# A change to a kernel

A Trainium2 kernel in Tile for eight cores. Each change is traced through the code before it is run; then its result is given, and at the end why.

## The inputs

From the reference program:

~~~python
D_MODEL = 1024
BATCH = 1
SEQ = 2048
DEPTH = 2
GRID_W = 64
CTX_LEN = 256
N_MIXERS = 2
N_A = (DEPTH + 1) // 2
N_B = DEPTH // 2
N_HEADS = 8
NOPE_DIM = 128
ROPE_DIM = 64
V_DIM = 128
Q_LORA = 384
KV_LORA = 256
ATTN_W = N_HEADS * V_DIM
MLA_IN = Q_LORA + KV_LORA + ROPE_DIM + ATTN_W
ROPE_BASE = 10000.0
Q_BLOCK = 128
CONV_W = D_MODEL
CONV_K = 31
CONV_PAD = CONV_K // 2
EPS = 1e-6
kernel_name = "hybrid_mla_conformer_prefix_dit"
_drawn_inputs = setup_float32
def setup_float32(seed: int = 0) -> dict:
    key = jax.random.key(0)
    ks = iter(jax.random.split(key, 32))
    f32 = jnp.float32
    def nrm(shape, scale):
        return jax.random.normal(next(ks), shape, f32) * scale
    d = D_MODEL
    return {
        "x": nrm((BATCH, SEQ, d), 1.0),
        "c": nrm((BATCH, d), 1.0),
        "ctx": nrm((BATCH, CTX_LEN, d), 1.0),
        "c_ctx": nrm((d,), 1.0),
        "w_mod": nrm((DEPTH, d, 3 * d), 0.3 * d ** -0.5),
        "b_mod": nrm((DEPTH, 3 * d), 0.01),
        "g_pre": 1.0 + nrm((DEPTH, d), 0.02),
        "g_post": 1.0 + nrm((DEPTH, d), 0.02),
        "mla_w_in": nrm((N_A, d, MLA_IN), d ** -0.5),
        "mla_g_q": 1.0 + nrm((N_A, Q_LORA), 0.02),
        "mla_w_uq": nrm((N_A, Q_LORA, N_HEADS * (NOPE_DIM + ROPE_DIM)), Q_LORA ** -0.5),
        "mla_g_kv": 1.0 + nrm((N_A, KV_LORA), 0.02),
        "mla_w_ukv": nrm((N_A, KV_LORA, N_HEADS * (NOPE_DIM + V_DIM)), KV_LORA ** -0.5),
        "mla_w_o": nrm((N_A, ATTN_W, d), ATTN_W ** -0.5),
        "cv_w_in": nrm((N_B, d, 3 * CONV_W), d ** -0.5),
        "cv_w_dw": nrm((N_B, CONV_K, 1, CONV_W), CONV_K ** -0.5),
        "cv_b_dw": nrm((N_B, CONV_W), 0.01),
        "cv_g_ln": 1.0 + nrm((N_B, CONV_W), 0.02),
        "cv_b_ln": nrm((N_B, CONV_W), 0.01),
        "cv_w_o": nrm((N_B, CONV_W, d), CONV_W ** -0.5),
    }
def setup_float32(seed=0):
    import zlib
    import numpy as np
    out = dict(_drawn_inputs(seed))
    spreads = {}
    factors = {'ctx': 5.01,
     'c_ctx': 3.106,
     'b_mod': 3.262,
     'g_pre': 8.0,
     'g_post': 8.0,
     'mla_g_q': 8.0,
     'mla_g_kv': 8.0,
     'cv_b_dw': 46.778,
     'cv_g_ln': 35.909,
     'cv_b_ln': 64.0}
    for name, (base, spread) in spreads.items():
        noise = np.random.default_rng([zlib.crc32(name.encode()), seed]).standard_normal(out[name].shape)
        drawn = base * np.exp(spread * noise) if base else spread * noise
        out[name] = __import__('jax').numpy.asarray(drawn.astype(out[name].dtype))
    for name, factor in factors.items():
        out[name] = (out[name] * factor).astype(out[name].dtype)
    return out
def setup_inputs():
    return {k: jnp.asarray(v).astype(jnp.bfloat16) for k, v in setup_float32(0).items()}
~~~

## The kernel

This version passes the check below. Parts that the changes do not touch are left out, as marked.

~~~python
import math
import numpy as np
import concourse.bass as bass
from concourse import mybir
ACT = mybir.ActivationFunctionType
ALU = mybir.AluOpType
AX = mybir.AxisListType
BF = mybir.dt.bfloat16
F16 = mybir.dt.float16
F32 = mybir.dt.float32
CORES = ("core_a", "core_b", "hbm")
GROUPS = [list(range(8))]
EPS = 1e-6
NT = 320
def input_shard_spec():
    return {
        "ctx": (None, CORES, None),
        "w_mod": (None, None, CORES),
        "b_mod": (None, CORES),
        "mla_w_uq": (None, None, CORES),
        "mla_w_ukv": (None, None, CORES),
    }
def _rope_tables():
    half = 32
    freqs = (1.0 / (10000.0 ** (np.arange(0, half, 2, dtype=np.float32) / half))).astype(np.float32)
    t = np.arange(2048)
    rows = (t // 64).astype(np.float32)
    cols = (t % 64).astype(np.float32)
    ar = rows[None, :] * freqs[:, None]
    ac = cols[None, :] * freqs[:, None]
    cos = np.concatenate([np.cos(ar), np.cos(ar), np.cos(ac), np.cos(ac)], 0)
    sin = np.concatenate([-np.sin(ar), np.sin(ar), -np.sin(ac), np.sin(ac)], 0)
    return np.concatenate([cos, sin], 0).astype(np.float16)
def kernel(tc, ins, outs):
    nc = tc.nc
    tq_np = _rope_tables()
    tk_np = np.zeros((8, 128, 288), np.float16)
    for r in range(8):
        tk_np[r, :, 0:256] = tq_np[:, 256 * r:256 * r + 256]
        tk_np[r, 0:64, 256:288] = 1.0
    mask_np = np.ones((8, 128, 32), np.float16)
    mask_np[0, :, 0:16] = 0.0
    mask_np[7, :, 16:32] = 0.0
    e_np = (np.arange(128)[:, None] % 64 == np.arange(128)[None, :] % 64).astype(np.float16)
    i32_np = (np.arange(128)[:, None] % 32 == np.arange(32)[None, :]).astype(np.float16)
    eye_np = np.eye(128, dtype=np.float16)
    tq_d = nc.inline_tensor(tq_np, name="ropeq")
    tk_d = nc.inline_tensor(tk_np, name="ropek")
    mask_d = nc.inline_tensor(mask_np, name="halomask")
    e_d = nc.inline_tensor(e_np, name="foldmat")
    i32_d = nc.inline_tensor(i32_np, name="eyestack")
    eye_d = nc.inline_tensor(eye_np, name="eye16")
    u_dram = nc.dram_tensor("u_scratch", [1024, 288], F16, kind="Internal")
    wd_dram = nc.dram_tensor("wd_scratch", [1024, 32], BF, kind="Internal")
    pool_cm = tc.sbuf_pool(name="sb", bufs=1)
    psum_cm = tc.psum_pool(name="ps", bufs=1)
    with pool_cm as sb, psum_cm as ps:
        cur = [0]
        def alloc(shape, dt, name, at=None):
            n = mybir.dt.size(dt)
            for s in shape[1:]:
                n *= s
            n = (n + 31) // 32 * 32
            if at is None:
                off = cur[0]
                cur[0] += n
            else:
                off = at[0]
                at[0] += n
            return sb.tile(shape, dt, name=name, offset=off)
        banks = [ps.tile([128, 512], F32, name=f"bank{i}") for i in range(8)]
        ident = alloc([128, 128], F16, "ident")
        identb = alloc([128, 128], BF, "identb")
        ones = alloc([128, 128], BF, "ones")
        emat = alloc([128, 128], F16, "emat")
        i32m = alloc([128, 32], F16, "i32m")
# ... lines 77 to 81 left out
        msend0 = alloc([128, 6], F32, "msend0")
        msend1 = alloc([128, 4], F32, "msend1")
        coef = alloc([128, 64], F32, "coef")
        gp1 = alloc([1, 1024], BF, "gp1")
        gg1bc = alloc([128, 1024], F16, "gg1bc")
        xT = alloc([128, 8, NT], BF, "xT")
        sg = alloc([128, 8, 288], F16, "sg")
        wo = alloc([128, 8, 1024], BF, "wo")
        cwo = alloc([128, 8, 1024], BF, "cwo")
        wc = alloc([128, 256, 32], F16, "wc")
        osend = alloc([128, 8, 288], F16, "osend")
        ot = alloc([128, 8, 288], F16, "ot")
        small = alloc([128, 64], F32, "small")
        r1 = [cur[0]]
        win = alloc([128, 8, 1728], BF, "win", r1)
        wm0 = alloc([128, 8, 384], BF, "wm0", r1)
        wm1 = alloc([128, 8, 384], BF, "wm1", r1)
        wkr = alloc([128, 8, 128], BF, "wkr", r1)
        r1_end = r1[0]
        r1b = [cur[0]]
        cwin = alloc([128, 8, 3072], BF, "cwin", r1b)
        r1_end = max(r1_end, r1b[0])
        r2_start = r1_end
        r2 = [r2_start]
        kvall = alloc([128, 3, 8, 288], F16, "kvall", r2)
        cqall = alloc([128, 3, 8, 256], F16, "cqall", r2)
        r2f = [r2[0]]
        xin = alloc([128, 3, 1024], BF, "xin", r2f)
        vrow = alloc([56, 128], BF, "vrow", r2f)
        xn = alloc([128, 3, 1024], F16, "xn", r2f)
        h = alloc([128, 8, NT], F16, "h", r2f)
        cvec = alloc([128, 2, 8], BF, "cvec", r2f)
        csil = alloc([128, 8, 2], F16, "csil", r2f)
        csig = alloc([128, 2, 8], F32, "csig", r2f)
        bmt = alloc([1, 2, 384], BF, "bmt", r2f)
        rs0 = alloc([128, NT], F16, "rs0", r2f)
        lnt = alloc([128, NT], F32, "lnt", r2f)
        lsq = alloc([128, 5, 288], BF, "lsq", r2f)
        rsq = alloc([128, 2, 288], F16, "rsq", r2f)
        kvsend = alloc([128, 3, 288], F16, "kvsend", r2f)
        cqsend = alloc([128, 3, 256], F16, "cqsend", r2f)
        tk = alloc([128, 288], F16, "tk", r2f)
        abk = alloc([128, 288], F16, "abk", r2f)
        gsig = alloc([128, 2, 288], F16, "gsig", r2f)
        wd = alloc([32, 1024], BF, "wd", r2f)
        wdT = alloc([128, 8, 32], BF, "wdT", r2f)
        wv = alloc([128, 8, 4, 8], BF, "wv", r2f)
        r2a = [r2f[0]]
        uq = alloc([128, 3, 256], BF, "uq", r2a)
        ukv = alloc([128, 2, 256], BF, "ukv", r2a)
        qn = alloc([128, 2048], F16, "qn", r2a)
        qr = alloc([128, 2048], F16, "qr", r2a)
        kn = alloc([128, 2304], F16, "kn", r2a)
        v = alloc([128, 18, 129], F16, "v", r2a)
        r2b = [r2[0]]
        tq = alloc([128, 2048], F16, "tq", r2a)
        ab = alloc([128, 512], F16, "ab", r2b)
        pt_ = [alloc([128, 2304], F16, f"p{i}", r2b) for i in range(2)]
        ptr = [alloc([128, 18, 128], F16, f"ptr{i}", r2b) for i in range(3)]
        on = [alloc([128, 128], F16, f"on{i}", r2b) for i in range(2)]
        mx = [alloc([128, 8], F32, f"mx{i}", r2b) for i in range(4)]
        r2c = [r2_start]
        og = alloc([128, 8, 288], F16, "og", r2c)
        yg = alloc([128, 8, 288], F16, "yg", r2c)
        ysq = alloc([128, 8, 288], BF, "ysq", r2c)
        x1 = alloc([128, 8, 288], F16, "x1", r2c)
        h1 = alloc([128, 8, 288], F16, "h1", r2c)
        rsy = alloc([128, 288], F16, "rsy", r2c)
        rs1 = alloc([128, 288], F16, "rs1", r2c)
# ... lines 151 to 166 left out
        outsb = alloc([128, 2, 1024], BF, "outsb", r2c)
        r2d = [r1[0] * 0 + cur[0]]
        every = alloc([128, 8, 2, 1024], BF, "every", r2d)
        E_ = mybir.EngineType
        order_cm = tc.manual_schedule(engines={E_.PE, E_.DVE, E_.Activation, E_.SP, E_.Pool})
        with order_cm:
            pid = nc.sync.partition_id()
            xd = ins["x"][0]
            nc.sync.dma_start(out=xin[:, 0, :], in_=xd[bass.ds(pid * 256, 128), :])
            nc.sync.dma_start(out=xin[:, 1, :], in_=xd[bass.ds(pid * 256 + 128, 128), :])
            nc.scalar.dma_start(out=cvec[:, 0, :], in_=ins["c"][0].rearrange("(p k) -> p k", p=128))
            nc.scalar.dma_start(out=cvec[:, 1, :], in_=ins["c_ctx"].rearrange("(p k) -> p k", p=128))
            nc.scalar.dma_start(out=xin[32:64, 2, :], in_=ins["ctx"][0])
            nc.sync.dma_start(out=xin[0:16, 2, :], in_=xd[bass.ds((pid * 256 + 2032) % 2048, 16), :])
            nc.sync.dma_start(out=xin[16:32, 2, :], in_=xd[bass.ds((pid * 256 + 256) % 2048, 16), :])
            nc.scalar.dma_start(out=wm0[:], in_=ins["w_mod"][0].rearrange("(p k) n -> p k n", p=128))
            nc.scalar.dma_start(out=ident[:], in_=eye_d[:, :])
            nc.scalar.dma_start(out=bmt[:], in_=ins["b_mod"][:, :].unsqueeze(0))
            nc.vector.memset(ones[:], 1.0)
            nc.vector.memset(eps[:], EPS)
            nc.vector.memset(small[:, 0:3], 1024.0)
            nc.gpsimd.memset(v[:, :, 128:129], 1.0)
            nc.gpsimd.memset(wdT[:], 0.0)
            nc.gpsimd.memset(osend[:, 0, 0:16], 0.0)
            nc.gpsimd.memset(osend[:, 7, 16:32], 0.0)
            w = ins["mla_w_in"][0].rearrange("(k p) n -> p k n", p=128)
            nc.sync.dma_start(out=vrow[0:8, :], in_=ins["g_pre"][0].rearrange("(k n) -> k n", n=128))
            nc.sync.dma_start(out=win[:, :, 0:704], in_=w[:, :, 0:704])
            for i, ap in enumerate([ins["g_pre"][1], ins["g_post"][0], ins["cv_b_dw"][0], ins["cv_g_ln"][0], ins["cv_b_ln"][0]]):
                nc.sync.dma_start(out=vrow[8 * i + 8:8 * i + 16, :], in_=ap.rearrange("(k n) -> k n", n=128))
            nc.sync.dma_start(out=vrow[48:51, :], in_=ins["mla_g_q"][0].rearrange("(k n) -> k n", n=128))
            nc.sync.dma_start(out=vrow[51:53, :], in_=ins["mla_g_kv"][0].rearrange("(k n) -> k n", n=128))
            nc.sync.dma_start(out=tk[:], in_=tk_d[bass.ds(pid, 1), :, :].rearrange("o p n -> p (o n)"))
            nc.sync.dma_start(out=emat[:], in_=e_d[:, :])
            nc.sync.dma_start(out=win[:, :, 704:1728], in_=w[:, :, 704:1728])
            nc.sync.dma_start(out=uq[:, :, 0:192], in_=ins["mla_w_uq"][0].rearrange("(k p) n -> p k n", p=128))
            nc.sync.dma_start(out=ukv[:], in_=ins["mla_w_ukv"][0].rearrange("(k p) n -> p k n", p=128))
            nc.scalar.activation(csil[:].rearrange("p k s -> p s k"), cvec[:], ACT.Silu)
            nc.scalar.preload_act_table_set("natural_log_exp_and_others")
            mps = banks[7]
            def modulation(l, wm, ns):
                for i in range(3):
                    o = mps[:, i * 2:i * 2 + ns]
                    for k in range(8):
                        nc.tensor.matmul(o, lhsT=wm[:, k, 128 * i:128 * i + 128], rhs=csil[:, k, 0:ns], start=k == 0, stop=False)
                    nc.tensor.matmul(o, lhsT=bmt[0:1, l, 128 * i:128 * i + 128], rhs=ones[0:1, 0:ns], start=False, stop=True)
            def gather(dst, src, pattern):
                with tc.collective(replica_groups=GROUPS, shared_outs=[dst], sems=1) as cc:
                    (recv,) = cc.sems
                    inc = cc.remote_dma_broadcast_einops(dst, src, remote_sem=recv, repeat=pattern)
                    cc.wait_inc(recv, inc, acquire=[dst])
            def rstd(out, src, tmp, n):
                nc.scalar.activation(tmp, src, ACT.Ln, bias=eps[0:tmp.shape[0], :], scale=1.0 / n)
                nc.scalar.activation(out, tmp, ACT.Exp, scale=-0.5)
            nc.scalar.activation(xn[:, 0, :].bitcast(BF), xin[:, 0, :], ACT.Square, accum_out=small[:, 0:1])
            nc.vector.tensor_copy(identb[:], ident[:])
            nc.vector.tensor_tensor_reduce(xn[:, 1, :].bitcast(BF), xin[:, 1, :], xin[:, 1, :], 1.0, 0.0, ALU.mult, ALU.add, small[:, 1:2])
            nc.scalar.activation(xn[0:64, 2, :].bitcast(BF), xin[0:64, 2, :], ACT.Square, accum_out=small[0:64, 2:3])
            rstd(small[:, 8:11], small[:, 0:3], small[:, 4:7], 1024)
            for t in range(3):
                np_ = 128 if t < 2 else 64
                nc.vector.tensor_scalar(xn[0:np_, t, :], xin[0:np_, t, :], small[0:np_, 8 + t:9 + t], None, op0=ALU.mult)
            modulation(0, wm0, 2)
            nc.vector.tensor_copy(msend0[:], mps[:, 0:6])
            gather(mall0[:], msend0[:], "R p f -> S p R f")
            vps = banks[6][:].bitcast(BF)
            nc.tensor.transpose(vps[:, 0:8], vrow[0:8, :], identb[0:8, 0:8])
            nc.vector.tensor_copy(vecs[:, 0:8], vps[:, 0:8])
            G_PRE0, G_PRE1, G_POST0, B_DW, G_LN, B_LN = (vecs[:, 8 * i:8 * i + 8] for i in range(6))
# ... lines 236 to 253 left out
            nc.vector.tensor_tensor(h[:, :, 0:32], h[:, :, 0:32], m0[:, 0:8, 0].unsqueeze(2).to_broadcast([128, 8, 32]), op=ALU.add)
            def rotate(eng, wt, s0, d0):
                src = wt[:, :, s0:s0 + 64].rearrange("p k (a b i) -> p k a b i", a=2, b=2)
                dst = wt[:, :, d0:d0 + 64].rearrange("p k (a b i) -> p k a b i", a=2, b=2)
                return src, dst
# ... lines 259 to 286 left out
            for j in range(3):
                for k in range(8):
                    nc.tensor.matmul(cqps[j], lhsT=win[:, k, 128 * j:128 * j + 128], rhs=h[:, k, 32:288], start=k == 0, stop=k == 7)
                nc.scalar.activation(lsq[:, 2 + j, 0:256], cqps[j], ACT.Square)
            sq_ = banks[3][:, 0:256]
            def gate_mm(m):
                gp = banks[4 + m % 4][:, 0:288]
                for k in range(8):
                    nc.tensor.matmul(gp, lhsT=win[:, k, 704 + 128 * m:832 + 128 * m], rhs=h[:, k, 0:288], start=k == 0, stop=k == 7)
                return gp
            def gate_act(m):
                nc.scalar.activation(sg[:, m, :], banks[4 + m % 4][:, 0:288], ACT.Silu)
            gate_mm(0)
            for j in range(3):
                nc.tensor.matmul(sq_, lhsT=ones[:], rhs=lsq[:, 2 + j, 0:256], start=j == 0, stop=j == 2)
# ... lines 302 to 313 left out
            nc.sync.dma_start(out=wm1[:], in_=ins["w_mod"][1].rearrange("(p k) n -> p k n", p=128))
            nc.sync.dma_start(out=wo[:], in_=ins["mla_w_o"][0].rearrange("(k p) n -> p k n", p=128))
            nc.sync.dma_start(out=i32m[:], in_=i32_d[:, :])
            nc.sync.dma_start(out=wd[0:31, :], in_=ins["cv_w_dw"][0, :, 0, :])
            nc.sync.dma_start(out=gp1[:], in_=ins["g_post"][1:2, :])
            nc.sync.dma_start(out=maskt[:], in_=mask_d[bass.ds(pid, 1), :, :].rearrange("o p n -> p (o n)"))
            for m in range(1, 4):
                gate_mm(m)
                gate_act(m - 1)
            for m in range(4, 8):
                gate_mm(m)
                gate_act(m - 1)
            gate_act(7)
            nc.scalar.preload_act_table_set("natural_log_exp_and_others")
            for t in range(3):
                np_ = 128 if t < 2 else 32
                xb = banks[t][:].bitcast(BF)
                for k in range(8):
                    nc.tensor.transpose(xb[:, k * np_:(k + 1) * np_], xin[0:np_, t, 128 * k:128 * k + 128], identb[0:np_, 0:np_])
                pv = xb[:, 0:8 * np_].rearrange("p (k n) -> p k n", k=8)
                if t < 2:
                    nc.vector.tensor_copy(xT[:, :, 32 + 128 * t:160 + 128 * t], pv)
                else:
                    nc.vector.tensor_copy(xT[:, :, 0:32], pv)
            nc.vector.tensor_tensor(gg0, m0[:, 16:24, 0], G_POST0, op=ALU.mult)
            SC = 1.0 / math.sqrt(192.0)
            kv_f = kvall[:].rearrange("p c r f -> p c (r f)")
            cq_f = cqall[:].rearrange("p c r f -> p c (r f)")
            kchunks = [(0, 512), (512, 512), (1024, 512), (1536, 512), (2048, 256)]
            for i, (c0, n) in enumerate(kchunks):
                bk = banks[i % 4][:, 0:n]
                for c in range(2):
                    nc.tensor.matmul(bk, lhsT=ukv[:, c, 0:128], rhs=kv_f[:, c, c0:c0 + n], start=c == 0, stop=c == 1)
                nc.scalar.copy(kn[:, c0:c0 + n], bk)
            for i in range(5):
                bk = banks[4 + i % 4]
                nt_ = 4 if i < 4 else 2
                for j in range(nt_):
                    t0 = (4 * i + j) * 128
                    for c in range(2):
                        nc.tensor.matmul(bk[:, 128 * j:128 * j + 128], lhsT=kv_f[:, c, t0:t0 + 128], rhs=ukv[:, c, 128:256], start=c == 0, stop=c == 1)
                nc.vector.tensor_copy(v[:, 4 * i:4 * i + nt_, 0:128], bk[:, 0:128 * nt_].rearrange("p (t n) -> p t n", n=128))
            nc.vector.tensor_scalar(tq[:], tq[:], SC, None, op0=ALU.mult)
            def queries(i, bks):
                c0 = 512 * i
                for c in range(3):
                    nc.tensor.matmul(bks[0][:], lhsT=uq[:, c, 0:128], rhs=cq_f[:, c, c0:c0 + 512], start=c == 0, stop=c == 2)
                nc.scalar.activation(qn[:, c0:c0 + 512], bks[0][:], ACT.Copy, scale=SC)
                for c in range(3):
                    nc.tensor.matmul(bks[1][:], lhsT=uq[:, c, 128:256], rhs=cq_f[:, c, c0:c0 + 512], start=c == 0, stop=c == 2)
                nc.vector.tensor_tensor(qr[:, c0:c0 + 512], bks[1][:], tq[:, c0:c0 + 512], op=ALU.mult)
            for i in range(4):
                queries(i, [banks[2 * i % 8], banks[(2 * i + 1) % 8]])
            kr = kv_f[:, 2, :]
            modulation(1, wm1, 1)
            nc.vector.tensor_copy(msend1[:, 0:3], mps[:, 0:6].rearrange("p (i s) -> p i s", s=2)[:, :, 0])
            nc.vector.memset(msend1[:, 3:4], 0.0)
            wps = banks[6][:].bitcast(BF)
            for m in range(8):
                nc.tensor.transpose(wps[:, m * 32:m * 32 + 31], wd[0:31, 128 * m:128 * m + 128], identb[0:31, 0:31])
            nc.vector.tensor_copy(wdT[:, :, 0:31], wps[:, 0:256].rearrange("p (m t) -> p m t", t=32)[:, :, 0:31])
            nc.gpsimd.dma_start(out=wd_dram[:, :].rearrange("(m p) t -> p m t", p=128), in_=wdT[:])
            for s in range(4):
                for g in range(4):
                    nc.gpsimd.dma_start(out=wv[32 * s:32 * s + 32, :, g, :], in_=wd_dram[:, 8 * s:8 * s + 8].rearrange("(m g c) j -> g c m j", g=4, c=32)[g])
            nc.gpsimd.tensor_tensor(
                wc[:],
                i32m[:].unsqueeze(1).to_broadcast([128, 256, 32]),
                wv[:].rearrange("p m g j -> p (m g j)").unsqueeze(2).to_broadcast([128, 256, 32]),
                op=ALU.mult,
            )
            cw = ins["cv_w_in"][0].rearrange("(k p) n -> p k n", p=128)
            obank = banks[7]
            otp = obank[:].bitcast(F16)[:, 512:640]
            ring = [0]
            def chunk(i, j, use):
                c0, n = kchunks[j]
                bk = banks[ring[0] % 7]
                ring[0] += 1
                use.append(bk)
                qs = slice(128 * i, 128 * i + 128)
                nc.tensor.matmul(bk[:, 0:n], lhsT=qn[:, qs], rhs=kn[:, c0:c0 + n], start=True, stop=False)
                nc.tensor.matmul(bk[:, 0:n], lhsT=qr[:, qs], rhs=kr[:, c0:c0 + n], start=False, stop=True)
                nc.vector.reduce_max(mx[i % 4][:, j:j + 1], bk[:, 0:n], axis=AX.X)
            def values(i, c_lo, c_hi):
                pt = ptr[i % 3]
                for c in range(c_lo, c_hi):
                    nc.tensor.matmul(obank[:, 0:129], lhsT=pt[:, c, :], rhs=v[:, c, :], start=c == 0, stop=c == 17)
                if c_hi == 18:
                    m = mx[i % 4]
                    nc.vector.reciprocal(m[:, 6:7], obank[:, 128:129])
                    nc.vector.tensor_scalar(on[i % 2][:], obank[:, 0:128], m[:, 6:7], None, op0=ALU.mult)
            def turn(t):
                nc.tensor.transpose(otp, on[t % 2][:], ident[:])
                r, o = t // 2, 32 + 128 * (t % 2)
                nc.vector.tensor_copy(osend[:, r, o:o + 128], otp)
                if t % 2 == 1 and r < 7:
                    nc.gpsimd.tensor_copy(osend[:, r + 1, 0:16], osend[:, r, 272:288])
                if t % 2 == 0 and r > 0:
                    nc.gpsimd.tensor_copy(osend[:, r - 1, 16:32], osend[:, r, 32:48])
            def head(i):
                use = []
                chunk(i, 0, use)
                chunk(i, 1, use)
                if i >= 4:
                    turn(i - 4)
                if i >= 3:
                    values(i - 3, 0, 9)
                chunk(i, 2, use)
                if i >= 3:
                    values(i - 3, 9, 18)
                chunk(i, 3, use)
                chunk(i, 4, use)
                m = mx[i % 4]
                nc.vector.tensor_reduce(m[:, 5:6], m[:, 0:5], AX.X, ALU.max, negate=True)
                return use
            def softmax(i, use):
                p = pt_[i % 2]
                for (c0, n), bk in zip(kchunks, use):
                    nc.scalar.activation(p[:, c0:c0 + n], bk[:, 0:n], ACT.Exp, bias=mx[i % 4][:, 5:6])
                if i < 15:
                    nc.sync.dma_start_transpose(out=ptr[i % 3][:], in_=p[:])
                    nc.sync.dma_start(out=cwin[:, i // 2, 1536 * (i % 2):1536 * (i % 2) + 1536], in_=cw[:, i // 2, 1536 * (i % 2):1536 * (i % 2) + 1536])
            for i in range(16):
                softmax(i, head(i))
            nc.sync.dma_start(out=cwin[:, 7, 1536:3072], in_=cw[:, 7, 1536:3072])
            nc.sync.dma_start(out=cwo[:], in_=ins["cv_w_o"][0].rearrange("(k p) n -> p k n", p=128))
            def flip(j):
                c0, n = kchunks[j]
                bk = banks[ring[0] % 7][:].bitcast(F16)
                ring[0] += 1
                for c in range(n // 128):
                    nc.tensor.transpose(bk[:, 128 * c:128 * c + 128], pt_[1][:, c0 + 128 * c:c0 + 128 * c + 128], ident[:])
                nc.vector.tensor_copy(ptr[15 % 3][:, c0 // 128:(c0 + n) // 128, :], bk[:, 0:n].rearrange("p (c q) -> p c q", q=128))
            turn(12)
            values(13, 0, 18)
            flip(0)
            flip(1)
            turn(13)
            flip(2)
            flip(3)
            flip(4)
            values(14, 0, 18)
            turn(14)
            values(15, 0, 18)
            turn(15)
        with tc.collective(replica_groups=GROUPS, shared_outs=[ot[:], mall1[:]], sems=2) as cc:
            ra, rb = cc.sems
            ia = cc.remote_dma_broadcast_einops(ot[:], osend[:], remote_sem=ra, rearrange="R p S f -> S p R f")
            ib = cc.remote_dma_broadcast_einops(mall1[:], msend1[:], remote_sem=rb, repeat="R p f -> S p R f")
            cc.wait_inc(ra, ia, acquire=[ot[:]])
            cc.wait_inc(rb, ib, acquire=[mall1[:]])
        nc.vector.tensor_tensor(og[:], ot[:], sg[:], op=ALU.mult)
        sy = banks[7][:, 0:288]
        for m in range(8):
            yp = banks[m % 4][:, 0:288]
            for k in range(8):
                nc.tensor.matmul(yp, lhsT=wo[:, k, 128 * m:128 * m + 128], rhs=og[:, k, :], start=k == 0, stop=k == 7)
            nc.scalar.activation(ysq[:, m, :], yp, ACT.Square)
            nc.vector.tensor_scalar(yg[:, m, :], yp, gg0[:, m:m + 1], None, op0=ALU.mult)
            nc.tensor.matmul(sy, lhsT=ones[:], rhs=ysq[:, m, :], start=m == 0, stop=m == 7)
        rstd(rsy[:], sy, lny[:], 1024)
# ... lines 476 to 489 left out
        nc.vector.tensor_tensor(h1[:, :, 0:32], h1[:, :, 0:32], maskt[:].unsqueeze(1).to_broadcast([128, 8, 32]), op=ALU.mult)
        def conv(m):
            for_m = u_dram[128 * m:128 * m + 128, :]
            nc.sync.dma_start(out=for_m, in_=usb[:, m, :])
            uu = ush[:, m % 2]
            for s in range(4):
                nc.sync.dma_start(out=uu[32 * s:32 * s + 32, :, 0:263], in_=for_m.rearrange("(g c) n -> c g n", c=32)[:, :, 8 * s + 1:8 * s + 264])
            cp = banks[6 + m % 2]
            for j in range(8):
                for g in range(4):
                    nc.tensor.matmul(cp[32 * g:32 * g + 32, 0:256], lhsT=wc[:, (m * 4 + g) * 8 + j, :], rhs=uu[:, g, j:j + 256], start=j == 0, stop=j == 7, tile_position=(0, 32 * g))
            nc.scalar.activation(cT[:, m, :], cp[:, 0:256], ACT.Identity, bias=B_DW[:, m:m + 1])
            nc.scalar.activation(csq[:, m, :], cp[:, 0:256], ACT.Square, bias=B_DW[:, m:m + 1])
        for m in range(8):
            b0 = banks[(m % 2) * 3][:, 0:288]
            b1 = banks[(m % 2) * 3 + 1][:, 0:288]
            b2 = banks[(m % 2) * 3 + 2][:, 0:256]
            for k in range(8):
                nc.tensor.matmul(b1, lhsT=cwin[:, k, 1024 + 128 * m:1152 + 128 * m], rhs=h1[:, k, :], start=k == 0, stop=k == 7)
            for k in range(8):
                nc.tensor.matmul(b0, lhsT=cwin[:, k, 128 * m:128 * m + 128], rhs=h1[:, k, :], start=k == 0, stop=k == 7)
            for k in range(8):
                nc.tensor.matmul(b2, lhsT=cwin[:, k, 2048 + 128 * m:2176 + 128 * m], rhs=h1[:, k, 32:288], start=k == 0, stop=k == 7)
            sgm = usig[:, m % 2, :]
            nc.scalar.activation(sgm, b1, ACT.Sigmoid)
            nc.vector.tensor_tensor(usb[:, m, 16:272], b0[:, 32:288], sgm[:, 32:288], op=ALU.mult)
            nc.vector.tensor_tensor(usb[:, m, 0:16], b0[:, 0:16], sgm[:, 0:16], op=ALU.mult)
            nc.vector.tensor_tensor(usb[:, m, 272:288], b0[:, 16:32], sgm[:, 16:32], op=ALU.mult)
            nc.scalar.activation(gs[:, m, :], b2, ACT.Sigmoid)
            nc.vector.tensor_tensor(gs[:, m, :], b2, gs[:, m, :], op=ALU.mult)
            conv(m)
        for t in range(2):
# ... lines 522 to 573 left out
~~~

## The check

Each version is built for the chip and then run in the instruction-level simulator with its race detector on. The run must end, and the outputs must be finite and agree with the reference within bounds. A version can fail by a data race, a semaphore race, a deadlock, NaN or inf, wrong values, a read of memory that it has not written, or a refusal by the build. The simulator fills memory that was never written with NaN and refuses most reads of bytes that still belong to an earlier tile. Tile gives a tile its slot at its first write; tiles of one tag take their slots in the order in which the code first writes them, while other ready work may be reordered; a deadlock over slots is found when the kernel is built.

## Change 1, to the kernel above

~~~diff
--- before.py
+++ after.py
@@ -44,7 +44,7 @@
     e_np = (np.arange(128)[:, None] % 64 == np.arange(128)[None, :] % 64).astype(np.float16)
     i32_np = (np.arange(128)[:, None] % 32 == np.arange(32)[None, :]).astype(np.float16)
     eye_np = np.eye(128, dtype=np.float16)
-    tq_d = nc.inline_tensor(tq_np, name="ropeq")
+    tq_d = nc.inline_tensor((tq_np.astype(np.float32) / math.sqrt(192.0)).astype(np.float16), name="ropeq")
     tk_d = nc.inline_tensor(tk_np, name="ropek")
     mask_d = nc.inline_tensor(mask_np, name="halomask")
     e_d = nc.inline_tensor(e_np, name="foldmat")
@@ -88,28 +88,36 @@
         sg = alloc([128, 8, 288], F16, "sg")
         wo = alloc([128, 8, 1024], BF, "wo")
         cwo = alloc([128, 8, 1024], BF, "cwo")
+        r_x = [cur[0] - 16384]
+        xin2 = alloc([128, 3, 1024], BF, "xin2", r_x)
         wc = alloc([128, 256, 32], F16, "wc")
         osend = alloc([128, 8, 288], F16, "osend")
         ot = alloc([128, 8, 288], F16, "ot")
         small = alloc([128, 64], F32, "small")
         r1 = [cur[0]]
-        win = alloc([128, 8, 1728], BF, "win", r1)
+        win = alloc([128, 8, 704], BF, "win", r1)
         wm0 = alloc([128, 8, 384], BF, "wm0", r1)
         wm1 = alloc([128, 8, 384], BF, "wm1", r1)
         wkr = alloc([128, 8, 128], BF, "wkr", r1)
-        r1_end = r1[0]
         r1b = [cur[0]]
-        cwin = alloc([128, 8, 3072], BF, "cwin", r1b)
-        r1_end = max(r1_end, r1b[0])
+        cwin = alloc([128, 8, 2048], BF, "cwin", r1b)
+        r1g = [max(r1[0], r1b[0])]
+        r1h = [r1g[0]]
+        wing = alloc([128, 8, 1024], BF, "wing", r1g)
+        cwing = alloc([128, 8, 1024], BF, "cwing", r1h)
+        r1_end = r1g[0]
         r2_start = r1_end
         r2 = [r2_start]
         kvall = alloc([128, 3, 8, 288], F16, "kvall", r2)
         cqall = alloc([128, 3, 8, 256], F16, "cqall", r2)
+        h = alloc([128, 8, NT], F16, "h", r2)
+        wd = alloc([32, 1024], BF, "wd", r2)
+        wdT = alloc([128, 8, 32], BF, "wdT", r2)
+        wv = alloc([128, 8, 4, 8], BF, "wv", r2)
         r2f = [r2[0]]
         xin = alloc([128, 3, 1024], BF, "xin", r2f)
         vrow = alloc([56, 128], BF, "vrow", r2f)
         xn = alloc([128, 3, 1024], F16, "xn", r2f)
-        h = alloc([128, 8, NT], F16, "h", r2f)
         cvec = alloc([128, 2, 8], BF, "cvec", r2f)
         csil = alloc([128, 8, 2], F16, "csil", r2f)
         csig = alloc([128, 2, 8], F32, "csig", r2f)
@@ -122,10 +130,6 @@
         cqsend = alloc([128, 3, 256], F16, "cqsend", r2f)
         tk = alloc([128, 288], F16, "tk", r2f)
         abk = alloc([128, 288], F16, "abk", r2f)
-        gsig = alloc([128, 2, 288], F16, "gsig", r2f)
-        wd = alloc([32, 1024], BF, "wd", r2f)
-        wdT = alloc([128, 8, 32], BF, "wdT", r2f)
-        wv = alloc([128, 8, 4, 8], BF, "wv", r2f)
         r2a = [r2f[0]]
         uq = alloc([128, 3, 256], BF, "uq", r2a)
         ukv = alloc([128, 2, 256], BF, "ukv", r2a)
@@ -172,33 +176,34 @@
         with order_cm:
             pid = nc.sync.partition_id()
             xd = ins["x"][0]
+            nc.scalar.preload_act_table_set("silu_and_others")
             nc.sync.dma_start(out=xin[:, 0, :], in_=xd[bass.ds(pid * 256, 128), :])
             nc.sync.dma_start(out=xin[:, 1, :], in_=xd[bass.ds(pid * 256 + 128, 128), :])
             nc.scalar.dma_start(out=cvec[:, 0, :], in_=ins["c"][0].rearrange("(p k) -> p k", p=128))
             nc.scalar.dma_start(out=cvec[:, 1, :], in_=ins["c_ctx"].rearrange("(p k) -> p k", p=128))
             nc.scalar.dma_start(out=xin[32:64, 2, :], in_=ins["ctx"][0])
+            nc.sync.dma_start(out=wm0[:], in_=ins["w_mod"][0].rearrange("(p k) n -> p k n", p=128))
             nc.sync.dma_start(out=xin[0:16, 2, :], in_=xd[bass.ds((pid * 256 + 2032) % 2048, 16), :])
             nc.sync.dma_start(out=xin[16:32, 2, :], in_=xd[bass.ds((pid * 256 + 256) % 2048, 16), :])
-            nc.scalar.dma_start(out=wm0[:], in_=ins["w_mod"][0].rearrange("(p k) n -> p k n", p=128))
             nc.scalar.dma_start(out=ident[:], in_=eye_d[:, :])
-            nc.scalar.dma_start(out=bmt[:], in_=ins["b_mod"][:, :].unsqueeze(0))
+            nc.gpsimd.dma_start(out=vrow[0:8, :], in_=ins["g_pre"][0].rearrange("(k n) -> k n", n=128))
+            nc.gpsimd.dma_start(out=bmt[:], in_=ins["b_mod"][:, :].unsqueeze(0))
+            for i, ap in enumerate([ins["g_pre"][1], ins["g_post"][0], ins["cv_b_dw"][0], ins["cv_g_ln"][0], ins["cv_b_ln"][0]]):
+                nc.gpsimd.dma_start(out=vrow[8 * i + 8:8 * i + 16, :], in_=ap.rearrange("(k n) -> k n", n=128))
+            nc.gpsimd.dma_start(out=vrow[48:51, :], in_=ins["mla_g_q"][0].rearrange("(k n) -> k n", n=128))
+            nc.gpsimd.dma_start(out=vrow[51:53, :], in_=ins["mla_g_kv"][0].rearrange("(k n) -> k n", n=128))
             nc.vector.memset(ones[:], 1.0)
             nc.vector.memset(eps[:], EPS)
             nc.vector.memset(small[:, 0:3], 1024.0)
-            nc.gpsimd.memset(v[:, :, 128:129], 1.0)
-            nc.gpsimd.memset(wdT[:], 0.0)
-            nc.gpsimd.memset(osend[:, 0, 0:16], 0.0)
-            nc.gpsimd.memset(osend[:, 7, 16:32], 0.0)
+            nc.vector.memset(v[:, :, 128:129], 1.0)
+            nc.vector.memset(wdT[:], 0.0)
+            nc.vector.memset(osend[:, 0, 0:16], 0.0)
+            nc.vector.memset(osend[:, 7, 16:32], 0.0)
             w = ins["mla_w_in"][0].rearrange("(k p) n -> p k n", p=128)
-            nc.sync.dma_start(out=vrow[0:8, :], in_=ins["g_pre"][0].rearrange("(k n) -> k n", n=128))
-            nc.sync.dma_start(out=win[:, :, 0:704], in_=w[:, :, 0:704])
-            for i, ap in enumerate([ins["g_pre"][1], ins["g_post"][0], ins["cv_b_dw"][0], ins["cv_g_ln"][0], ins["cv_b_ln"][0]]):
-                nc.sync.dma_start(out=vrow[8 * i + 8:8 * i + 16, :], in_=ap.rearrange("(k n) -> k n", n=128))
-            nc.sync.dma_start(out=vrow[48:51, :], in_=ins["mla_g_q"][0].rearrange("(k n) -> k n", n=128))
-            nc.sync.dma_start(out=vrow[51:53, :], in_=ins["mla_g_kv"][0].rearrange("(k n) -> k n", n=128))
+            nc.sync.dma_start(out=win[:], in_=w[:, :, 0:704])
             nc.sync.dma_start(out=tk[:], in_=tk_d[bass.ds(pid, 1), :, :].rearrange("o p n -> p (o n)"))
             nc.sync.dma_start(out=emat[:], in_=e_d[:, :])
-            nc.sync.dma_start(out=win[:, :, 704:1728], in_=w[:, :, 704:1728])
+            nc.sync.dma_start(out=wing[:], in_=w[:, :, 704:1728])
             nc.sync.dma_start(out=uq[:, :, 0:192], in_=ins["mla_w_uq"][0].rearrange("(k p) n -> p k n", p=128))
             nc.sync.dma_start(out=ukv[:], in_=ins["mla_w_ukv"][0].rearrange("(k p) n -> p k n", p=128))
             nc.scalar.activation(csil[:].rearrange("p k s -> p s k"), cvec[:], ACT.Silu)
@@ -223,11 +228,11 @@
             nc.vector.tensor_tensor_reduce(xn[:, 1, :].bitcast(BF), xin[:, 1, :], xin[:, 1, :], 1.0, 0.0, ALU.mult, ALU.add, small[:, 1:2])
             nc.scalar.activation(xn[0:64, 2, :].bitcast(BF), xin[0:64, 2, :], ACT.Square, accum_out=small[0:64, 2:3])
             rstd(small[:, 8:11], small[:, 0:3], small[:, 4:7], 1024)
+            modulation(0, wm0, 2)
+            nc.vector.tensor_copy(msend0[:], mps[:, 0:6])
             for t in range(3):
                 np_ = 128 if t < 2 else 64
                 nc.vector.tensor_scalar(xn[0:np_, t, :], xin[0:np_, t, :], small[0:np_, 8 + t:9 + t], None, op0=ALU.mult)
-            modulation(0, wm0, 2)
-            nc.vector.tensor_copy(msend0[:], mps[:, 0:6])
             gather(mall0[:], msend0[:], "R p f -> S p R f")
             vps = banks[6][:].bitcast(BF)
             nc.tensor.transpose(vps[:, 0:8], vrow[0:8, :], identb[0:8, 0:8])
@@ -292,7 +297,7 @@
             def gate_mm(m):
                 gp = banks[4 + m % 4][:, 0:288]
                 for k in range(8):
-                    nc.tensor.matmul(gp, lhsT=win[:, k, 704 + 128 * m:832 + 128 * m], rhs=h[:, k, 0:288], start=k == 0, stop=k == 7)
+                    nc.tensor.matmul(gp, lhsT=wing[:, k, 128 * m:128 * m + 128], rhs=h[:, k, 0:288], start=k == 0, stop=k == 7)
                 return gp
             def gate_act(m):
                 nc.scalar.activation(sg[:, m, :], banks[4 + m % 4][:, 0:288], ACT.Silu)
@@ -320,21 +325,8 @@
             for m in range(1, 4):
                 gate_mm(m)
                 gate_act(m - 1)
-            for m in range(4, 8):
-                gate_mm(m)
-                gate_act(m - 1)
-            gate_act(7)
+            gate_act(3)
             nc.scalar.preload_act_table_set("natural_log_exp_and_others")
-            for t in range(3):
-                np_ = 128 if t < 2 else 32
-                xb = banks[t][:].bitcast(BF)
-                for k in range(8):
-                    nc.tensor.transpose(xb[:, k * np_:(k + 1) * np_], xin[0:np_, t, 128 * k:128 * k + 128], identb[0:np_, 0:np_])
-                pv = xb[:, 0:8 * np_].rearrange("p (k n) -> p k n", k=8)
-                if t < 2:
-                    nc.vector.tensor_copy(xT[:, :, 32 + 128 * t:160 + 128 * t], pv)
-                else:
-                    nc.vector.tensor_copy(xT[:, :, 0:32], pv)
             nc.vector.tensor_tensor(gg0, m0[:, 16:24, 0], G_POST0, op=ALU.mult)
             SC = 1.0 / math.sqrt(192.0)
             kv_f = kvall[:].rearrange("p c r f -> p c (r f)")
@@ -353,7 +345,6 @@
                     for c in range(2):
                         nc.tensor.matmul(bk[:, 128 * j:128 * j + 128], lhsT=kv_f[:, c, t0:t0 + 128], rhs=ukv[:, c, 128:256], start=c == 0, stop=c == 1)
                 nc.vector.tensor_copy(v[:, 4 * i:4 * i + nt_, 0:128], bk[:, 0:128 * nt_].rearrange("p (t n) -> p t n", n=128))
-            nc.vector.tensor_scalar(tq[:], tq[:], SC, None, op0=ALU.mult)
             def queries(i, bks):
                 c0 = 512 * i
                 for c in range(3):
@@ -362,26 +353,8 @@
                 for c in range(3):
                     nc.tensor.matmul(bks[1][:], lhsT=uq[:, c, 128:256], rhs=cq_f[:, c, c0:c0 + 512], start=c == 0, stop=c == 2)
                 nc.vector.tensor_tensor(qr[:, c0:c0 + 512], bks[1][:], tq[:, c0:c0 + 512], op=ALU.mult)
-            for i in range(4):
-                queries(i, [banks[2 * i % 8], banks[(2 * i + 1) % 8]])
+            queries(0, [banks[5], banks[6]])
             kr = kv_f[:, 2, :]
-            modulation(1, wm1, 1)
-            nc.vector.tensor_copy(msend1[:, 0:3], mps[:, 0:6].rearrange("p (i s) -> p i s", s=2)[:, :, 0])
-            nc.vector.memset(msend1[:, 3:4], 0.0)
-            wps = banks[6][:].bitcast(BF)
-            for m in range(8):
-                nc.tensor.transpose(wps[:, m * 32:m * 32 + 31], wd[0:31, 128 * m:128 * m + 128], identb[0:31, 0:31])
-            nc.vector.tensor_copy(wdT[:, :, 0:31], wps[:, 0:256].rearrange("p (m t) -> p m t", t=32)[:, :, 0:31])
-            nc.gpsimd.dma_start(out=wd_dram[:, :].rearrange("(m p) t -> p m t", p=128), in_=wdT[:])
-            for s in range(4):
-                for g in range(4):
-                    nc.gpsimd.dma_start(out=wv[32 * s:32 * s + 32, :, g, :], in_=wd_dram[:, 8 * s:8 * s + 8].rearrange("(m g c) j -> g c m j", g=4, c=32)[g])
-            nc.gpsimd.tensor_tensor(
-                wc[:],
-                i32m[:].unsqueeze(1).to_broadcast([128, 256, 32]),
-                wv[:].rearrange("p m g j -> p (m g j)").unsqueeze(2).to_broadcast([128, 256, 32]),
-                op=ALU.mult,
-            )
             cw = ins["cv_w_in"][0].rearrange("(k p) n -> p k n", p=128)
             obank = banks[7]
             otp = obank[:].bitcast(F16)[:, 512:640]
@@ -401,8 +374,7 @@
                     nc.tensor.matmul(obank[:, 0:129], lhsT=pt[:, c, :], rhs=v[:, c, :], start=c == 0, stop=c == 17)
                 if c_hi == 18:
                     m = mx[i % 4]
-                    nc.vector.reciprocal(m[:, 6:7], obank[:, 128:129])
-                    nc.vector.tensor_scalar(on[i % 2][:], obank[:, 0:128], m[:, 6:7], None, op0=ALU.mult)
+                    nc.vector.tensor_scalar(on[i % 2][:], obank[:, 0:128], obank[:, 128:129], None, op0=ALU.divide)
             def turn(t):
                 nc.tensor.transpose(otp, on[t % 2][:], ident[:])
                 r, o = t // 2, 32 + 128 * (t % 2)
@@ -415,8 +387,6 @@
                 use = []
                 chunk(i, 0, use)
                 chunk(i, 1, use)
-                if i >= 4:
-                    turn(i - 4)
                 if i >= 3:
                     values(i - 3, 0, 9)
                 chunk(i, 2, use)
@@ -426,6 +396,8 @@
                 chunk(i, 4, use)
                 m = mx[i % 4]
                 nc.vector.tensor_reduce(m[:, 5:6], m[:, 0:5], AX.X, ALU.max, negate=True)
+                if i >= 3:
+                    turn(i - 3)
                 return use
             def softmax(i, use):
                 p = pt_[i % 2]
@@ -433,11 +405,39 @@
                     nc.scalar.activation(p[:, c0:c0 + n], bk[:, 0:n], ACT.Exp, bias=mx[i % 4][:, 5:6])
                 if i < 15:
                     nc.sync.dma_start_transpose(out=ptr[i % 3][:], in_=p[:])
-                    nc.sync.dma_start(out=cwin[:, i // 2, 1536 * (i % 2):1536 * (i % 2) + 1536], in_=cw[:, i // 2, 1536 * (i % 2):1536 * (i % 2) + 1536])
+                    nc.sync.dma_start(out=cwin[:, i // 2, 1024 * (i % 2):1024 * (i % 2) + 1024], in_=cw[:, i // 2, 1024 * (i % 2):1024 * (i % 2) + 1024])
+            def ring_pair():
+                ring[0] += 2
+                return [banks[(ring[0] - 2) % 7], banks[(ring[0] - 1) % 7]]
+            def side_work():
+                modulation(1, wm1, 1)
+                nc.vector.tensor_copy(msend1[:, 0:3], mps[:, 0:6].rearrange("p (i s) -> p i s", s=2)[:, :, 0])
+                nc.vector.memset(msend1[:, 3:4], 0.0)
+                wps = obank[:].bitcast(BF)
+                for m in range(8):
+                    nc.tensor.transpose(wps[:, m * 32:m * 32 + 31], wd[0:31, 128 * m:128 * m + 128], identb[0:31, 0:31])
+                nc.vector.tensor_copy(wdT[:, :, 0:31], wps[:, 0:256].rearrange("p (m t) -> p m t", t=32)[:, :, 0:31])
+                nc.gpsimd.dma_start(out=wd_dram[:, :].rearrange("(m p) t -> p m t", p=128), in_=wdT[:])
+                for s in range(4):
+                    for g in range(4):
+                        nc.gpsimd.dma_start(out=wv[32 * s:32 * s + 32, :, g, :], in_=wd_dram[:, 8 * s:8 * s + 8].rearrange("(m g c) j -> g c m j", g=4, c=32)[g])
+                nc.gpsimd.tensor_tensor(
+                    wc[:],
+                    i32m[:].unsqueeze(1).to_broadcast([128, 256, 32]),
+                    wv[:].rearrange("p m g j -> p (m g j)").unsqueeze(2).to_broadcast([128, 256, 32]),
+                    op=ALU.mult,
+                )
             for i in range(16):
-                softmax(i, head(i))
-            nc.sync.dma_start(out=cwin[:, 7, 1536:3072], in_=cw[:, 7, 1536:3072])
-            nc.sync.dma_start(out=cwo[:], in_=ins["cv_w_o"][0].rearrange("(k p) n -> p k n", p=128))
+                use = head(i)
+                if i < 3:
+                    queries(i + 1, ring_pair())
+                if i == 1:
+                    side_work()
+                softmax(i, use)
+            nc.sync.dma_start(out=cwin[:, 7, 1024:2048], in_=cw[:, 7, 1024:2048])
+            nc.sync.dma_start(out=xin2[:, 0:2, :], in_=xd[bass.ds(pid * 256, 256), :].rearrange("(t p) n -> p t n", p=128))
+            nc.sync.dma_start(out=xin2[0:16, 2, :], in_=xd[bass.ds((pid * 256 + 2032) % 2048, 16), :])
+            nc.sync.dma_start(out=xin2[16:32, 2, :], in_=xd[bass.ds((pid * 256 + 256) % 2048, 16), :])
             def flip(j):
                 c0, n = kchunks[j]
                 bk = banks[ring[0] % 7][:].bitcast(F16)
@@ -445,24 +445,48 @@
                 for c in range(n // 128):
                     nc.tensor.transpose(bk[:, 128 * c:128 * c + 128], pt_[1][:, c0 + 128 * c:c0 + 128 * c + 128], ident[:])
                 nc.vector.tensor_copy(ptr[15 % 3][:, c0 // 128:(c0 + n) // 128, :], bk[:, 0:n].rearrange("p (c q) -> p c q", q=128))
-            turn(12)
+            def gate_late(m):
+                gp = banks[ring[0] % 7][:, 0:288]
+                ring[0] += 1
+                for k in range(8):
+                    nc.tensor.matmul(gp, lhsT=wing[:, k, 128 * m:128 * m + 128], rhs=h[:, k, 0:288], start=k == 0, stop=k == 7)
+                nc.scalar.activation(sg[:, m, :], gp, ACT.Silu)
             values(13, 0, 18)
             flip(0)
+            turn(13)
             flip(1)
-            turn(13)
+            gate_late(4)
             flip(2)
             flip(3)
             flip(4)
             values(14, 0, 18)
             turn(14)
             values(15, 0, 18)
+            gate_late(5)
             turn(15)
+            gate_late(6)
+            gate_late(7)
+            nc.scalar.preload_act_table_set("natural_log_exp_and_others")
+            for t in range(3):
+                np_ = 128 if t < 2 else 32
+                xb = banks[t][:].bitcast(BF)
+                for k in range(8):
+                    nc.tensor.transpose(xb[:, k * np_:(k + 1) * np_], xin2[0:np_, t, 128 * k:128 * k + 128], identb[0:np_, 0:np_])
+                pv = xb[:, 0:8 * np_].rearrange("p (k n) -> p k n", k=8)
+                if t < 2:
+                    nc.vector.tensor_copy(xT[:, :, 32 + 128 * t:160 + 128 * t], pv)
+                else:
+                    nc.vector.tensor_copy(xT[:, :, 0:32], pv)
         with tc.collective(replica_groups=GROUPS, shared_outs=[ot[:], mall1[:]], sems=2) as cc:
             ra, rb = cc.sems
             ia = cc.remote_dma_broadcast_einops(ot[:], osend[:], remote_sem=ra, rearrange="R p S f -> S p R f")
             ib = cc.remote_dma_broadcast_einops(mall1[:], msend1[:], remote_sem=rb, repeat="R p f -> S p R f")
             cc.wait_inc(ra, ia, acquire=[ot[:]])
             cc.wait_inc(rb, ib, acquire=[mall1[:]])
+        nc.gpsimd.memset(cwing[0:1, 0, 0:1], 0.0)
+        nc.gpsimd.memset(cwo[0:1, 0, 0:1], 0.0)
+        nc.sync.dma_start(out=cwing[:], in_=cw[:, :, 2048:3072])
+        nc.sync.dma_start(out=cwo[:], in_=ins["cv_w_o"][0].rearrange("(k p) n -> p k n", p=128))
         nc.vector.tensor_tensor(og[:], ot[:], sg[:], op=ALU.mult)
         sy = banks[7][:, 0:288]
         for m in range(8):
@@ -509,7 +533,7 @@
             for k in range(8):
                 nc.tensor.matmul(b0, lhsT=cwin[:, k, 128 * m:128 * m + 128], rhs=h1[:, k, :], start=k == 0, stop=k == 7)
             for k in range(8):
-                nc.tensor.matmul(b2, lhsT=cwin[:, k, 2048 + 128 * m:2176 + 128 * m], rhs=h1[:, k, 32:288], start=k == 0, stop=k == 7)
+                nc.tensor.matmul(b2, lhsT=cwing[:, k, 128 * m:128 * m + 128], rhs=h1[:, k, 32:288], start=k == 0, stop=k == 7)
             sgm = usig[:, m % 2, :]
             nc.scalar.activation(sgm, b1, ACT.Sigmoid)
             nc.vector.tensor_tensor(usb[:, m, 16:272], b0[:, 32:288], sgm[:, 32:288], op=ALU.mult)
~~~

### Trace

1. The diff, in order.
- `tq_d`: the rope table is scaled by 1/sqrt(192) on the host.
- Allocation: `xin2` lies over `cwo`. `win` is cut to 704 columns, and `wing`/`cwing` share an offset. `cwin` is cut to 2048 columns. `h`, `wd`, `wdT`, `wv` move from `r2f` to `r2`. `gsig` is dropped.
- Loads: `wm0` goes to the sync queue; `vrow` and `bmt` go to gpsimd; four memsets go to vector.
- `modulation(0)` moves before the `xn` scaling.
- `gate_mm` reads `wing`. Gates 4 to 7 become `gate_late`. The `xT` transposes move to the end and read `xin2`.
- The `tq` scaling is removed. Only `queries(0)` stays early; queries 1 to 3 and `side_work` enter the head loop.
- The reciprocal becomes a divide by `obank[:, 128:129]`; `turn(i - 3)` moves to the end of `head`.
- `cwin` loads use 1024-column halves; `cwing` and `cwo` load after the collective; `b2` reads `cwing`.

2. Rope table. `tq_np` holds cos and sin, and float16 of the value divided by 13.86 is what the removed vector line produced, apart from rounding. `tk_np` is still built from unscaled `tq_np`. The `tq` load is in left-out lines. This closes.

3. `xin2` and `cwo`. `r_x = [cur[0] - 16384]` follows `cwo`, which is 8*1024*2 = 16384 bytes, so `xin2` (6144 bytes) is the head of `cwo`. All `xin2` reads are transposes before the collective, and `cwo` is first written after it. `xin2` rows 0:16 and 16:32 of slot 2 are written, and the transposes read 32 rows there. This closes.

4. `wing` and `cwing`. `win` 11264 + `wm0` 6144 + `wm1` 6144 + `wkr` 2048 = 25600; `cwin` is 32768. So `wing` starts at +32768 and `r1_end` is +49152, as before (8*3072*2). `gate_late(7)` is the last `wing` reader, and `cwing` is first written after it. `every` covers 32768 bytes and does not reach `cwing`. This closes.

5. PSUM in the loop. `head(0)` takes ring 0 to 4, and the pair takes banks 5, 6. `head(1)` takes ring 7 to 11, which is banks 0 to 4, and these need the exps of `softmax(0)` first. `head(2)` again takes banks 0 to 4. Thus `head(1)` cannot start on PE until ACT has read `bk` with `bias=mx[0][:, 5:6]`. That fact matters below.

6. Divide. `obank[:, 128:129]` is a pointer scalar in PSUM beside one PSUM tensor input. The Trainium skill's PSUM page says pointer scalars do not count toward the one-PSUM-input limit. This closes.

7. The moved `h`, `wd`, `wdT`, `wv` shorten `r2f`. Do tiles of `r2b`, which start at the same base `r2[0]`, now reach tiles that are still live? In bytes from that base, `r2f`:
- `xin` 0–6144, `vrow` –6400, `xn` –12544, `cvec` –12576, `csil` 12576–12608, `csig` –12672, `bmt` 12672–14208;
- `rs0` –14848, `lnt` –16128, `lsq` –19008, `rsq` –20160, `kvsend` –21888, `cqsend` –23424, `tk` –24000, `abk` –24576.
`r2a` starts at 24576, so `uq` is 24576–26112.
`r2b`:
- `ab` 0–1024, `p0` –5632, `p1` –10240, `ptr0` 10240–14848, `ptr1` –19456, `ptr2` –24064, `on0` –24320, `on1` –24576;
- `mx0` 24576–24608, up to `mx3` at 24704.
Before the change 9344 more bytes (h 5120, gsig 1152, wd 2048, wdT 512, wv 512) stood before `uq`, so `mx` lay clear of it. Now the four `mx` tiles sit on `uq`'s first 128 bytes, which hold `uq[:, 0, 0:64]`.

8. Is `uq` dead by the time `mx` is written? No. The first write of `mx0` is `nc.vector.reduce_max(mx[i % 4][:, j:j + 1], ...)` in `head(0)`. After that, `queries(1)`, `queries(2)` and `queries(3)` at i = 0, 1, 2 read `lhsT=uq[:, c, 0:128]`. In the earlier code all four `queries` stood before the loop.

9. What follows. A tile takes its bytes at its first write, and the release of `uq` depends on all of its accessors, the last being `queries(3)` on PE after `head(2)`. So the vector `reduce_max` waits for `queries(3)`. On PE, `queries(3)` stands behind `head(1)` and `head(2)`. `chunk(1, 0)` writes bank 0, which must first be read by the exp of `softmax(0)`. That exp needs `mx[0][:, 5:6]`, made from `mx0`, whose first write is the waiting instruction. The chain closes on itself: `mx0` → `queries(3)` → `head(1)` → exp(0) → `mx0`. The order inside each engine is held by `tc.manual_schedule`, so no reordering breaks it.

10. Second place of the same kind: `csil` and `bmt` lie under `ptr0`, and `modulation(1, wm1, 1)` now reads them in `side_work` at i = 1, while `ptr0` is first written by the transpose of `softmax(0)`. The release wait here would reach PE after `head(1)` and `queries(2)`, neither of which needs `ptr0`, so alone this resolves. Likewise `cwin`'s first write at i = 0 waits for `wm1`'s reader at i = 1; the SP queue stalls, and PE needs nothing behind it before `head(3)`. No cycle arises from either.

11. The late work. `side_work` uses bank 7 before `values(0)` at i = 3. `turn(i - 3)` at the end of `head` follows `values(i - 3, 9, 18)`, and `on` is written by that call. `turn(12)` falls in `head(15)`, then 13, 14, 15 follow. Every `osend` block is written. This closes.

12. Weighing. The overlap of `mx` with `uq` is certain on every schedule and is met in the first head. With slots released only after the last accessor it is a cycle, which the build should report as a deadlock. Were the bytes handed over in code order instead, `queries(1)` would read `uq` bytes owned by `mx0`, and the failure would be that read. The first reading follows the stated release rule, so a deadlock is forecast.

Verdict before the run: it deadlocks (chance of passing: 4 in 100).

### Result

The version deadlocked.

~~~text
concourse.bass_interp.DeadlockException: Deadlock detected!
Tile cwing_138 (needed by I-1421, InstMemset from kernel.py::486) is waiting for a slot of tag 'offset=107264 bytes=16384 bufs=1 align_bytes=32' of pool 'sb' (bufs=1); all of that tag's slots are held by wing_137.
Tile mx0_175 (needed by I-529, InstTensorReduce from kernel.py::370) is waiting for a slot of tag 'offset=182528 bytes=32 bufs=1 align_bytes=32' of pool 'sb' (bufs=1); live tiles on the bytes of that tag's free slots: uq_160.
If the tiles on a line above must be live at the same time, raise bufs= for their tag or give some of them another tag.
If tiles on the same bytes must be live at the same time, give one of them other bytes, for example with offset= or a larger ring window.
Core 0, ins I-532, InstTensorReduce from kernel.py::370 deadlocked waiting for instruction I-529, InstTensorReduce from kernel.py::370 to start in instruction I-532
Core 0, ins I-535, InstTensorReduce from kernel.py::370 deadlocked waiting for instruction I-532, InstTensorReduce from kernel.py::370 to start in instruction I-535
Core 0, ins I-542, InstTensorReduce from kernel.py::398 deadlocked waiting for instruction I-532, InstTensorReduce from kernel.py::370 to complete in instruction I-542
Core 0, ins I-542, InstTensorReduce from kernel.py::398 deadlocked waiting for instruction I-538, InstTensorReduce from kernel.py::370 to complete in instruction I-542
Core 0, ins I-550, InstTensorTensor from kernel.py
~~~

## Trying a fix

Steps 7 to 9 found this fault. The message's mx0_175 waits at offset 182528 for uq_160; I-529, the tensor reduce of line 370, is the first `reduce_max`. The cwing_138 line is only downstream, since wing_137 waits for the late gates. The message is cut. Moving `mx` to `r2a` separates it from `uq`.

~~~diff
--- before.py
+++ after.py
@@ -144,5 +144,5 @@
         ptr = [alloc([128, 18, 128], F16, f"ptr{i}", r2b) for i in range(3)]
         on = [alloc([128, 128], F16, f"on{i}", r2b) for i in range(2)]
-        mx = [alloc([128, 8], F32, f"mx{i}", r2b) for i in range(4)]
+        mx = [alloc([128, 8], F32, f"mx{i}", r2a) for i in range(4)]
         r2c = [r2_start]
         og = alloc([128, 8, 288], F16, "og", r2c)
~~~

Behind `tq` the four `mx` tiles take 206656 to 206784, clear of `uq` and every tile live in the loop; `r2a` still ends 1024 bytes lower than in the passing kernel. The waits of `ptr0` for `csil` and `bmt`, and of `cwin` for `wm1`, end at `side_work` without a cycle. What remains is what the deadlock hid: the divide with a PSUM scalar, the late gates, the reloads after the collective, and left-out readers. Chance of passing: 80 in 100.

The patched version stopped with an error in the simulator.

~~~text
concourse.bass_interp.WorkerFailure: Worker process crashed during simulation: 1 (exit code 1), 2 (exit code 1), 3 (exit code 1), 4 (exit code 1), 5 (exit code 1), 6 (exit code 1), 7 (exit code 1), 8 (exit code 1)
Worker 1 raised NotImplementedError: DVE TensorScalarPtr wait:S[PE_88]>=298 out=[dt.float16@on0_173_set:[[128, 128], [1, 128]]] in=[dt.float32@bank7_107_set:[[512, 128], [1, 128]], dt.float32@bank7_107_set+128:[[512, 128], [1, 1]]] op0=AluOpType.divide reverse0=False op1=AluOpType.bypass reverse1=False apply_transpose=False is_tensor_scalar_addr=False is_scalar_tensor_tensor=False is_tensor_tensor_scan=False negate_second_output=False  update:S[DVE_88]++1 layer=timed_kernel: divide has no VectorE implementation on trn2 (neuron-cc rejects it); use GpSimd
(The other workers' errors are in this exception's `raised`, and on stderr.)
~~~

### A second try, on top of the first

The first try's cause holds: the wait of `mx0` for `uq` is gone, the kernel builds, and the simulator now reaches a second fault that the deadlock hid. The message names a VectorE tensor-scalar that writes `on0_173_set` from `bank7_107_set` with `op0=AluOpType.divide`, and says that divide has no VectorE implementation on trn2. That is the change's line in `values`, which divides `obank[:, 0:128]` by `obank[:, 128:129]`; step 6 checked only where the operands lie, not the operation. The message suggests GpSimd, but `obank` is PSUM, which GpSimd cannot read. The repair has to supply the reciprocal of the sum and a multiply, as before the change. `m` is still bound and column 6 of `mx` is otherwise unused. No other printed line uses divide. The message refers to stderr for the other workers' errors, which are not shown.

~~~diff
--- before.py
+++ after.py
@@ -375,5 +375,6 @@
                 if c_hi == 18:
                     m = mx[i % 4]
-                    nc.vector.tensor_scalar(on[i % 2][:], obank[:, 0:128], obank[:, 128:129], None, op0=ALU.divide)
+                    nc.vector.reciprocal(m[:, 6:7], obank[:, 128:129])
+                    nc.vector.tensor_scalar(on[i % 2][:], obank[:, 0:128], m[:, 6:7], None, op0=ALU.mult)
             def turn(t):
                 nc.tensor.transpose(otp, on[t % 2][:], ident[:])
~~~

Both lines stood in the passing kernel, so the operation is known to run. In `head(i)` the reciprocal writes `mx[(i - 3) % 4]`, while the running head writes `mx[i % 4]`; the late calls use `mx1`, `mx2` and `mx3`, column 6 only. No byte is added. The remaining risk lies past this point: the late gates and `xT` transposes, the reload of `cwing` and `cwo`, and the left-out lines after them, none of which had been reached. Chance of passing: 85 in 100.

The patched version passed the check.

The patched version passed the check; it was not run on a chip. The first run shows the wait of `mx0` gone, and the second shows the late gates, transposes and reloads clean. The patch cures both faults and adds no order. It gives up one part of the change, the divide. `ptr0` over `csil` and `bmt`, and `cwin` over `wm1`, still hold the SP queue until `side_work`; giving those tiles other bytes would remove these waits.

## Why change 1 failed

The rule, that a tile waits for the live tile on its bytes, is in the deadlock message; the cycle is in the code. Before the change, `uq` stood 9344 bytes above `mx0` and all four queries preceded the loop.

The divide plays no part in that cycle. Its own rule is in the second message: VectorE on trn2 has no divide. The reciprocal and multiply had kept `values` clear of it.

On a chip. The build stops while the instructions are being ordered, so no program exists and nothing reaches a chip.

The trace in hindsight. The forecast of a deadlock was right. Steps 7 to 9 decided it. The message reports the first link of the chain; the rest, through `queries(3)`, `head(1)` and the exp, is read from the code. Step 2 leaned on the left-out `tq` load, and said so. The patched version keeps `ptr0` over `csil` and `bmt`, and `cwin` over `wm1`, so step 10's finding of no cycle is confirmed. It also keeps the `wing`/`cwing` and `xin2`/`cwo` overlaps of steps 3 and 4.

Step 6 is right about the limit on PSUM inputs, but its "This closes" does not hold: it asked where the operands lie and not whether the engine has the operation. The deadlock hid that fault, so the version would have failed without the overlap too.

To carry over. When a change moves hand-placed tiles or moves uses of a tile later, recompute in bytes which tiles overlap it while it is live. Then ask whether the new tile's first write must precede the old tile's last use. When a change swaps an operation, ask first whether that engine has it, and then whether its operands are allowed.
